# Order of the MoE set-up loads: second-gate rows and final-norm row against the first experts' weights

A Trainium2 kernel in Tile, reviewed for correctness before it was run.

## The reference

~~~python
import jax, jax.numpy as jnp
from jax import lax
import numpy as np
D_MODEL = 1024
BATCH = 1
SEQ = 512
DEPTH = 2
CTX_LEN = 256
GRID_W = 64
HEAD_DIM = 64
ATTN_HEADS = 8
ATTN_KV_HEADS = 2
ATTN_GROUP = ATTN_HEADS // ATTN_KV_HEADS
WINDOW = 128
ATTN_BLOCK = 128
RET_HEADS = 8
RET_DK = 64
RET_DV = 64
RET_CHUNK = 128
FOURIER_GROUPS = 4
FOURIER_DIM = 128
ATTN_WIDTH = ATTN_HEADS * HEAD_DIM
KV_WIDTH = ATTN_KV_HEADS * HEAD_DIM
RET_QK_WIDTH = RET_HEADS * RET_DK
RET_WIDTH = RET_HEADS * RET_DV
FOURIER_WIDTH = FOURIER_GROUPS * FOURIER_DIM
N_BRANCH = 3
IN_WIDTHS = (ATTN_WIDTH, KV_WIDTH, KV_WIDTH, RET_QK_WIDTH, RET_QK_WIDTH, RET_WIDTH, RET_WIDTH, FOURIER_WIDTH, N_BRANCH * D_MODEL)
IN_COLS = sum(IN_WIDTHS)
N_GROUPS = 4
EXPERTS_PER_GROUP = 8
N_EXPERTS = N_GROUPS * EXPERTS_PER_GROUP
TOP_K = 2
EXPERT_HIDDEN = 512
MOE_BLOCK = 128
ROPE_BASE = 10000.0
NORM_EPS = 1e-6
GN_EPS = 1e-5
kernel_name = "hybrid_flow_backbone"
F32 = jnp.float32
def split_points():
    pts, acc = [], 0
    for w in IN_WIDTHS[:-1]:
        acc += w
        pts.append(acc)
    return pts
def rmsnorm(x, g):
    xf = x.astype(F32)
    y = xf * lax.rsqrt(jnp.mean(xf * xf, axis=-1, keepdims=True) + NORM_EPS)
    return (y * g.astype(F32)).astype(x.dtype)
def modulate(h, shift, scale):
    return h * (1.0 + scale) + shift
def rope_table(pos, n_freq):
    inv = ROPE_BASE ** (-jnp.arange(n_freq, dtype=F32) / n_freq)
    ang = pos[:, None] * inv[None, :]
    return jnp.cos(ang), jnp.sin(ang)
def rotate(x, cos, sin):
    f = x.shape[-1] // 2
    x1, x2 = x[..., :f], x[..., f:]
    c = cos[None, :, None, :].astype(x.dtype)
    s = sin[None, :, None, :].astype(x.dtype)
    return jnp.concatenate([x1 * c - x2 * s, x1 * s + x2 * c], axis=-1)
def axial_rope(x, row_cs, col_cs):
    h = x.shape[-1] // 2
    return jnp.concatenate([rotate(x[..., :h], *row_cs), rotate(x[..., h:], *col_cs)], axis=-1)
def window_attention(q, k, v, kc, vc, sink):
    B, N, H, Dh = q.shape
    L = kc.shape[1]
    nb = N // ATTN_BLOCK
    nw = 3 * ATTN_BLOCK
    scale = Dh ** -0.5
    qb = q.reshape(B, nb, ATTN_BLOCK, ATTN_KV_HEADS, ATTN_GROUP, Dh)
    def windows(t):
        tp = jnp.pad(t, ((0, 0), (ATTN_BLOCK, ATTN_BLOCK), (0, 0), (0, 0)))
        tb = tp.reshape(B, nb + 2, ATTN_BLOCK, ATTN_KV_HEADS, Dh)
        return jnp.concatenate([tb[:, :-2], tb[:, 1:-1], tb[:, 2:]], axis=2)
    kw, vw = windows(k), windows(v)
    kpos = jnp.arange(-ATTN_BLOCK, N + ATTN_BLOCK).reshape(nb + 2, ATTN_BLOCK)
    kpos = jnp.concatenate([kpos[:-2], kpos[1:-1], kpos[2:]], axis=1)
    qpos = jnp.arange(N).reshape(nb, ATTN_BLOCK)
    kp = kpos[:, None, :]
    valid = (jnp.abs(qpos[:, :, None] - kp) <= WINDOW) & (kp >= 0) & (kp < N)
    s_loc = jnp.einsum('bnqhgd,bnkhd->bnhgqk', qb, kw).astype(F32) * scale
    s_loc = jnp.where(valid[None, :, None, None], s_loc, -jnp.inf)
    s_ctx = jnp.einsum('bnqhgd,blhd->bnhgql', qb, kc).astype(F32) * scale
    s_snk = jnp.broadcast_to(sink.astype(F32).reshape(1, 1, ATTN_KV_HEADS, ATTN_GROUP, 1, 1), s_loc.shape[:-1] + (1,))
    p = jax.nn.softmax(jnp.concatenate([s_loc, s_ctx, s_snk], axis=-1), axis=-1).astype(v.dtype)
    o = (jnp.einsum('bnhgqk,bnkhd->bnqhgd', p[..., :nw], vw)
         + jnp.einsum('bnhgql,blhd->bnqhgd', p[..., nw:nw + L], vc))
    return o.reshape(B, N, H * Dh)
def context_attention(q, k, v, sink):
    B, L, H, Dh = q.shape
    qg = q.reshape(B, L, ATTN_KV_HEADS, ATTN_GROUP, Dh)
    s = jnp.einsum('bqhgd,bkhd->bhgqk', qg, k).astype(F32) * (Dh ** -0.5)
    s_snk = jnp.broadcast_to(sink.astype(F32).reshape(1, ATTN_KV_HEADS, ATTN_GROUP, 1, 1), s.shape[:-1] + (1,))
    p = jax.nn.softmax(jnp.concatenate([s, s_snk], axis=-1), axis=-1)[..., :L].astype(v.dtype)
    o = jnp.einsum('bhgqk,bkhd->bqhgd', p, v)
    return o.reshape(B, L, H * Dh)
def fourier_mix(u):
    B, N, _ = u.shape
    ug = u.astype(F32).reshape(B, N, FOURIER_GROUPS, FOURIER_DIM)
    z = jnp.fft.fft2(ug, axes=(1, 3), norm='ortho')
    return jnp.real(z).reshape(B, N, FOURIER_WIDTH).astype(u.dtype)
def retention_chunked(q, k, v, lg, s0, inclusive):
    B, N, H, dk = q.shape
    dv = v.shape[-1]
    nc = N // RET_CHUNK
    qc = q.astype(F32).reshape(B, nc, RET_CHUNK, H, dk)
    kc = k.astype(F32).reshape(B, nc, RET_CHUNK, H, dk)
    vc = v.astype(F32).reshape(B, nc, RET_CHUNK, H, dv)
    i = jnp.arange(RET_CHUNK)
    diff = i[:, None] - i[None, :]
    mask = (diff >= 0) if inclusive else (diff > 0)
    dec = jnp.where(mask[None], jnp.exp(jnp.where(mask, diff, 0).astype(F32)[None] * lg[:, None, None]), 0.0)
    inner = jnp.einsum('bcihd,bcjhd->bchij', qc, kc) * dec[None, None]
    o_inner = jnp.einsum('bchij,bcjhe->bcihe', inner, vc)
    fi = i.astype(F32)
    zeta = jnp.exp((RET_CHUNK - 1 - fi)[:, None] * lg[None, :])
    u = jnp.einsum('bcjhd,jh,bcjhe->bchde', kc, zeta, vc)
    g_chunk = jnp.exp(RET_CHUNK * lg)[None, :, None, None]
    def step(s, u_c):
        return g_chunk * s + u_c, s
    _, s_prev = lax.scan(step, s0.astype(F32), jnp.moveaxis(u, 1, 0))
    s_prev = jnp.moveaxis(s_prev, 0, 1)
    xi = jnp.exp((fi + 1.0)[:, None] * lg[None, :])
    o_cross = jnp.einsum('bcihd,ih,bchde->bcihe', qc, xi, s_prev)
    return (o_inner + o_cross).reshape(B, N, H, dv)
def context_states(k, v, lg_f, lg_b):
    L = k.shape[1]
    m = jnp.arange(L, dtype=F32)
    w_f = jnp.exp((L - 1 - m)[:, None] * lg_f[None, :])
    w_b = jnp.exp(m[:, None] * lg_b[None, :])
    kf, vf = k.astype(F32), v.astype(F32)
    s_f = jnp.einsum('blhd,lh,blhe->bhde', kf, w_f, vf)
    s_b = jnp.einsum('blhd,lh,blhe->bhde', kf, w_b, vf)
    return s_f, s_b
def bidir_retention(q, k, v, lg_f, lg_b, s_f, s_b):
    flip = lambda t: jnp.flip(t, axis=1)
    o_f = retention_chunked(q, k, v, lg_f, s_f, True)
    o_b = flip(retention_chunked(flip(q), flip(k), flip(v), lg_b, s_b, False))
    return o_f + o_b
def retention_out(o, g):
    B, T = o.shape[0], o.shape[1]
    mu = jnp.mean(o, axis=-1, keepdims=True)
    var = jnp.mean(jnp.square(o - mu), axis=-1, keepdims=True)
    on = ((o - mu) * lax.rsqrt(var + GN_EPS)).reshape(B, T, RET_WIDTH)
    return (jax.nn.silu(g.astype(F32)) * on).astype(g.dtype)
def token_mixer(hc, hl, w_in, sink, dec_f, dec_b, w_ba, w_bf, w_br, w_out, row_cs, col_cs, ret_cs, need_ctx):
    B, L, _ = hc.shape
    h = jnp.concatenate([hc, hl], axis=1)
    T = h.shape[1]
    proj = h @ w_in
    qa, ka, va, qr, kr, vr, gr, fu, gates = jnp.split(proj, split_points(), axis=-1)
    qa = qa.reshape(B, T, ATTN_HEADS, HEAD_DIM)
    ka = ka.reshape(B, T, ATTN_KV_HEADS, HEAD_DIM)
    va = va.reshape(B, T, ATTN_KV_HEADS, HEAD_DIM)
    qr = qr.reshape(B, T, RET_HEADS, RET_DK)
    kr = kr.reshape(B, T, RET_HEADS, RET_DK) * (RET_DK ** -0.5)
    vr = vr.reshape(B, T, RET_HEADS, RET_DV)
    oa_l = window_attention(axial_rope(qa[:, L:], row_cs, col_cs), axial_rope(ka[:, L:], row_cs, col_cs),
                            va[:, L:], ka[:, :L], va[:, :L], sink)
    of_l = fourier_mix(fu[:, L:])
    lg_f = jax.nn.log_sigmoid(dec_f.astype(F32))
    lg_b = jax.nn.log_sigmoid(dec_b.astype(F32))
    s_f, s_b = context_states(kr[:, :L], vr[:, :L], lg_f, lg_b)
    or_l = bidir_retention(rotate(qr[:, L:], *ret_cs), rotate(kr[:, L:], *ret_cs), vr[:, L:], lg_f, lg_b, s_f, s_b)
    if need_ctx:
        zero = jnp.zeros_like(s_f)
        oa = jnp.concatenate([context_attention(qa[:, :L], ka[:, :L], va[:, :L], sink), oa_l], axis=1)
        of = jnp.concatenate([fourier_mix(fu[:, :L]), of_l], axis=1)
        orr = jnp.concatenate([bidir_retention(qr[:, :L], kr[:, :L], vr[:, :L], lg_f, lg_b, zero, zero), or_l], axis=1)
        g_r, g_m = gr, gates
    else:
        oa, of, orr = oa_l, of_l, or_l
        g_r, g_m = gr[:, L:], gates[:, L:]
    ret = retention_out(orr, g_r)
    ga, gf, gt = jnp.split(jax.nn.sigmoid(g_m), 3, axis=-1)
    y = (ga * (oa @ w_ba) + gf * (of @ w_bf) + gt * (ret @ w_br)) @ w_out
    if need_ctx:
        return y[:, :L], y[:, L:]
    return None, y
def expert_ffn(xb, e, w_g, w_u, w_d):
    return (jax.nn.silu(xb @ w_g[e]) * (xb @ w_u[e])) @ w_d[e]
def hier_moe(h, w_rg, b_rg, w_re, b_re, w_g, w_u, w_d):
    T, D = h.shape
    hf = h.astype(F32)
    lg_grp = hf @ w_rg.astype(F32) + b_rg.astype(F32)
    p_grp = jax.nn.softmax(lg_grp, axis=-1)
    grp = jnp.argmax(lg_grp, axis=-1)
    pg = jnp.take_along_axis(p_grp, grp[:, None], axis=1)
    lg_e = (hf @ w_re.astype(F32) + b_re.astype(F32)).reshape(T, N_GROUPS, EXPERTS_PER_GROUP)
    lg_in = jnp.take_along_axis(lg_e, grp[:, None, None], axis=1)[:, 0]
    top_v, top_i = lax.top_k(lg_in, TOP_K)
    w = pg * jax.nn.softmax(top_v, axis=-1)
    flat_e = (grp[:, None] * EXPERTS_PER_GROUP + top_i).reshape(-1).astype(jnp.int32)
    flat_w = w.reshape(-1)
    A = T * TOP_K
    flat_tok = jnp.repeat(jnp.arange(T, dtype=jnp.int32), TOP_K)
    order = jnp.argsort(flat_e)
    se, st, sw = flat_e[order], flat_tok[order], flat_w[order]
    counts = jnp.zeros((N_EXPERTS,), jnp.int32).at[flat_e].add(1)
    pcounts = (counts + MOE_BLOCK - 1) // MOE_BLOCK * MOE_BLOCK
    start = jnp.cumsum(counts) - counts
    pend = jnp.cumsum(pcounts)
    pstart = pend - pcounts
    dest = pstart[se] + jnp.arange(A, dtype=jnp.int32) - start[se]
    n_blocks = -(-A // MOE_BLOCK) + N_EXPERTS
    P = n_blocks * MOE_BLOCK
    buf_tok = jnp.full((P,), T, jnp.int32).at[dest].set(st)
    buf_w = jnp.zeros((P,), F32).at[dest].set(sw)
    blk_e = jnp.minimum(jnp.searchsorted(pend, jnp.arange(n_blocks, dtype=jnp.int32) * MOE_BLOCK, side='right'), N_EXPERTS - 1)
    h_pad = jnp.concatenate([h, jnp.zeros((1, D), h.dtype)], axis=0)
    xb = h_pad[buf_tok].reshape(n_blocks, MOE_BLOCK, D)
    y = lax.map(lambda a: expert_ffn(a[0], a[1], w_g, w_u, w_d), (xb, blk_e))
    out = jnp.zeros((T + 1, D), F32).at[buf_tok].add(y.reshape(P, D).astype(F32) * buf_w[:, None])
    return out[:T].astype(h.dtype)
def setup_inputs(seed: int = 0) -> dict:
    key = jax.random.key(seed)
    ks = jax.random.split(key, 24)
    D = D_MODEL
    nrm = lambda k, shape, s: jax.random.normal(k, shape, F32) * s
    base_logit = jnp.asarray(np.log(2.0 ** (5 + np.arange(RET_HEADS)) - 1.0).astype(np.float32))
    return {
        'x': nrm(ks[0], (BATCH, SEQ, D), 1.0),
        'c': nrm(ks[1], (BATCH, D), 1.0),
        'ctx': nrm(ks[2], (BATCH, CTX_LEN, D), 1.0),
        'c_ctx': nrm(ks[3], (D,), 1.0),
        'norm_mix': 1.0 + nrm(ks[4], (DEPTH, D), 0.05),
        'norm_ffn': 1.0 + nrm(ks[5], (DEPTH, D), 0.05),
        'w_ada': nrm(ks[6], (DEPTH, D, 6 * D), 0.5 * D ** -0.5),
        'b_ada': nrm(ks[7], (DEPTH, 6 * D), 0.02),
        'w_in': nrm(ks[8], (DEPTH, D, IN_COLS), D ** -0.5),
        'attn_sink': nrm(ks[9], (DEPTH, ATTN_HEADS), 0.5),
        'ret_decay_fwd': base_logit[None, :] + nrm(ks[10], (DEPTH, RET_HEADS), 0.1),
        'ret_decay_bwd': base_logit[None, :] + nrm(ks[11], (DEPTH, RET_HEADS), 0.1),
        'w_branch_attn': nrm(ks[12], (DEPTH, ATTN_WIDTH, D), ATTN_WIDTH ** -0.5),
        'w_branch_fourier': nrm(ks[13], (DEPTH, FOURIER_WIDTH, D), FOURIER_WIDTH ** -0.5),
        'w_branch_ret': nrm(ks[14], (DEPTH, RET_WIDTH, D), RET_WIDTH ** -0.5),
        'w_out': nrm(ks[15], (DEPTH, D, D), D ** -0.5),
        'w_router_group': nrm(ks[16], (DEPTH, D, N_GROUPS), D ** -0.5),
        'b_router_group': nrm(ks[17], (DEPTH, N_GROUPS), 0.01),
        'w_router_expert': nrm(ks[18], (DEPTH, D, N_EXPERTS), D ** -0.5),
        'b_router_expert': nrm(ks[19], (DEPTH, N_EXPERTS), 0.01),
        'w_exp_gate': nrm(ks[20], (DEPTH, N_EXPERTS, D, EXPERT_HIDDEN), D ** -0.5),
        'w_exp_up': nrm(ks[21], (DEPTH, N_EXPERTS, D, EXPERT_HIDDEN), D ** -0.5),
        'w_exp_down': nrm(ks[22], (DEPTH, N_EXPERTS, EXPERT_HIDDEN, D), EXPERT_HIDDEN ** -0.5),
        'norm_final': 1.0 + nrm(ks[23], (D,), 0.05),
    }
def reference(x, c, ctx, c_ctx, norm_mix, norm_ffn, w_ada, b_ada, w_in, attn_sink, ret_decay_fwd, ret_decay_bwd,
              w_branch_attn, w_branch_fourier, w_branch_ret, w_out, w_router_group, b_router_group,
              w_router_expert, b_router_expert, w_exp_gate, w_exp_up, w_exp_down, norm_final):
    B, N, D = x.shape
    L = ctx.shape[1]
    ROWS = N // GRID_W
    row = jnp.repeat(jnp.arange(ROWS, dtype=F32), GRID_W)
    col = jnp.tile(jnp.arange(GRID_W, dtype=F32), ROWS)
    row_cs = rope_table(row, HEAD_DIM // 4)
    col_cs = rope_table(col, HEAD_DIM // 4)
    ret_cs = rope_table(jnp.arange(N, dtype=F32), RET_DK // 2)
    xc, xl = ctx, x
    for l in range(DEPTH):
        need_ctx = l < DEPTH - 1
        mod_l = (jax.nn.silu(c) @ w_ada[l] + b_ada[l])[:, None, :]
        mod_c = (jax.nn.silu(c_ctx) @ w_ada[l] + b_ada[l])[None, None, :]
        sh1_l, sc1_l, g1_l, sh2_l, sc2_l, g2_l = jnp.split(mod_l, 6, axis=-1)
        sh1_c, sc1_c, g1_c, sh2_c, sc2_c, g2_c = jnp.split(mod_c, 6, axis=-1)
        hl = modulate(rmsnorm(xl, norm_mix[l]), sh1_l, sc1_l)
        hc = modulate(rmsnorm(xc, norm_mix[l]), sh1_c, sc1_c)
        yc, yl = token_mixer(hc, hl, w_in[l], attn_sink[l], ret_decay_fwd[l], ret_decay_bwd[l],
                             w_branch_attn[l], w_branch_fourier[l], w_branch_ret[l], w_out[l],
                             row_cs, col_cs, ret_cs, need_ctx)
        xl = xl + g1_l * yl
        hl2 = modulate(rmsnorm(xl, norm_ffn[l]), sh2_l, sc2_l)
        moe_args = (w_router_group[l], b_router_group[l], w_router_expert[l], b_router_expert[l],
                    w_exp_gate[l], w_exp_up[l], w_exp_down[l])
        if need_ctx:
            xc = xc + g1_c * yc
            hc2 = modulate(rmsnorm(xc, norm_ffn[l]), sh2_c, sc2_c)
            h2 = jnp.concatenate([hc2, hl2], axis=1)
            f = hier_moe(h2.reshape(-1, D), *moe_args).reshape(B, L + N, D)
            xc = xc + g2_c * f[:, :L]
            xl = xl + g2_l * f[:, L:]
        else:
            f = hier_moe(hl2.reshape(-1, D), *moe_args).reshape(B, N, D)
            xl = xl + g2_l * f
    return rmsnorm(xl, norm_final)
_drawn_inputs = setup_inputs
def setup_inputs(seed=0):
    import zlib
    import numpy as np
    out = dict(_drawn_inputs(seed))
    spreads = {}
    factors = {'attn_sink': 25.303, 'b_router_group': 35.15, 'b_router_expert': 6.661}
    for name, (base, spread) in spreads.items():
        noise = np.random.default_rng([zlib.crc32(name.encode()), seed]).standard_normal(out[name].shape)
        drawn = base * np.exp(spread * noise) if base else spread * noise
        out[name] = __import__('jax').numpy.asarray(drawn.astype(out[name].dtype))
    for name, factor in factors.items():
        out[name] = (out[name] * factor).astype(out[name].dtype)
    return out
~~~

## The kernel before

This version deadlocked:

~~~text
DeadlockException: Deadlock detected!
Tile g2_2882_17726 (needed by I-17772, InstDMACopy from kernel.py::914) is waiting for a slot of tag 'c8' of pool 'big' (bufs=20); all of that tag's slots are held by w_d_2855_17634, w_d_2856_17636, w_d_2887_17745, w_d_2888_17747, w_d_2893_17757, w_d_2894_17759, w_gu_2851_17626, w_gu_2852_17628, w_gu_2853_17630, w_gu_2854_17632, w_gu_2883_17737, w_gu_2884_17739, w_gu_2885_17741, w_gu_2886_17743, w_gu_2889_17749, w_gu_2890_17751, w_gu_2891_17753, w_gu_2892_17755, xl_2716_16834, xl_2717_16835.
If the tiles on a line above must be live at the same time, raise bufs= for their tag or give some of them another tag.
  line 1315, in kernel: nc = build(arrays)
  line 1309, in build: with tile.TileContext(nc, schedule_with_timeline_sim=True) as tc:
~~~

Parts that the change does not touch are left out, as marked.

~~~python
import math
from contextlib import ExitStack
import numpy as np
import concourse.bass as bass
import concourse.tile as tile
from concourse import mybir
from concourse._compat import with_exitstack
F32 = mybir.dt.float32
R32 = mybir.dt.float32r
I32 = mybir.dt.int32
U32 = mybir.dt.uint32
AF = mybir.ActivationFunctionType
OP = mybir.AluOpType
AX = mybir.AxisListType
ET = mybir.EngineType
PSUM = bass.MemoryType.PSUM
DRAM = bass.MemoryType.DRAM
D = 1024
NT = 6
SYNC = mybir.DependencyInfo(mybir.DependencyClass.Sync, mybir.DependencyReason.DATA)
T = 768
NE = 32
NEG = -1.0e30
BIG = 4194304.0
NSL = (1, 2)
SLOTS = ([4, 1, 5] + [4] * 3 + [3] * 5 + [2] * 18 + [1] * 3, [2, 2, 1] + [3] * 3 + [2] * 11 + [1] * 15)
# ... lines 27 to 40 left out
def blast(ap, n):
    k = len(ap.shape)
    return ap.unsqueeze(k).broadcast_to(list(ap.shape) + [n])
@with_exitstack
def tile_backbone(ctx: ExitStack, tc: tile.TileContext, a: dict, out: bass.AP, stop=None, dbg=None):
    nc = tc.nc
    PE, ACT, DVE, POOL, SP = nc.tensor, nc.scalar, nc.vector, nc.gpsimd, nc.sync
    big = ctx.enter_context(tc.tile_pool(name="big", bufs=20))
    raws = ctx.enter_context(tc.tile_pool(name="raws", bufs=4))
    hls = ctx.enter_context(tc.tile_pool(name="hls", bufs=3))
    w2 = ctx.enter_context(tc.tile_pool(name="w2", bufs=7))
    cst = ctx.enter_context(tc.tile_pool(name="cst", bufs=1))
    sm = ctx.enter_context(tc.tile_pool(name="sm", bufs=2))
    psmm = ctx.enter_context(tc.tile_pool(name="psmm", bufs=3, space=PSUM))
    pssc = ctx.enter_context(tc.tile_pool(name="pssc", bufs=2, space=PSUM))
    pstr = ctx.enter_context(tc.tile_pool(name="pstr", bufs=2, space=PSUM))
    psov = ctx.enter_context(tc.tile_pool(name="psov", bufs=1, space=PSUM))
    drp = ctx.enter_context(tc.tile_pool(name="drp", bufs=1, space=DRAM))
# ... lines 59 to 62 left out
    def unit(name, dtype=F32, n=2048):
        return big.tile([128, n], dtype, name=nm(name), tag="c8")
    def W2(name, n=512, dtype=F32):
        return w2.tile([128, n], dtype, name=nm(name), tag="w2")
    def ps(pool, tag):
        return pool.tile([128, 512], F32, name=nm(tag), tag=tag)
# ... lines 69 to 76 left out
    def small(n, name, dtype=F32, bufs=2):
        return sm.tile([128, n], dtype, name=nm(name), tag=name, bufs=bufs)
    def const(n, name, src=None, dtype=F32):
        t = cst.tile([128, n], dtype, name=name)
# ... lines 81 to 83 left out
    mod_d = drp.tile([2, 2, 6144], F32, name="mod_d")
    h2_d = [drp.tile([2 * n, 512], F32, name=f"h2_d{n}") for n in (768, 512)]
    y_d = [drp.tile([4 * n, 512], F32, name=f"y_d{n}") for n in (768, 512)]
    x_d = drp.tile([512, 1024], F32, name="x_d")
# ... lines 88 to 98 left out
    cs = cst.tile([128, 8 * 32], F32, name="cs", tag="V_")
# ... lines 100 to 142 left out
    def ada_now(l, q):
# ... lines 144 to 146 left out
        row = cst.tile([128, 512], F32, name=nm("arow"), tag="arow")
# ... lines 148 to 150 left out
    def ada_steps():
        for l, q in ((0, 1), (0, 2), (1, 0), (1, 1)):
            row = cst.tile([128, 512], F32, name=nm("arow"), tag="arow")
# ... lines 154 to 161 left out
        row = cst.tile([128, 512], F32, name=nm("arow"), tag="arow")
# ... lines 163 to 185 left out
    def split_load(src):
        r = raws.tile([128, 512], F32, name=nm("raw"), tag="raw")
        SP.dma_start(r, src)
        hl = hls.tile([128, 2, 512], R32, name=nm("hl"), tag="hl")
# ... lines 190 to 214 left out
    def proj(l, ft, segs):
        w = [split_load(a["w_in"][l, ft, hh]).rearrange("p w (k c) -> p w k c", k=4) for hh in range(2)]
        res = [psm() for _ in segs]
        for hh in range(2):
            for o, (h, lo, n) in list(zip(res, segs))[::-1 if l == 0 else 1]:
                for k in range(4):
                    kc = hh * 4 + k
# ... lines 222 to 253 left out
    SWAP = [(i + 16) % 32 for i in range(32)]
# ... lines 255 to 287 left out
    def decay_logs(l):
        dec = small(16, "dec", bufs=1)
        SP.dma_start(dec, bcast_rows(a["dec"][l:l + 1], 16))
        lg = cst.tile([128, 16], F32, name=f"lg{l}", tag="lg")
# ... lines 292 to 297 left out
        lgp = cst.tile([128, 8], F32, name=f"lgp{l}", tag="lgp")
        log_sigmoid(lgp, decp, 8)
        g128 = cst.tile([128, 8], F32, name=f"g128{l}", tag="g128")
        ACT.activation(g128, lgp, AF.Exp, scale=128.0)
        Z = cst.tile([128, 16], F32, name=f"Z{l}", tag="Z")
# ... lines 303 to 306 left out
        sink = cst.tile([128, 8], F32, name=f"sink{l}", tag="sink")
        SP.dma_start(sink, bcast_rows(a["sink"][l:l + 1], 8))
        nsink = cst.tile([128, 8], F32, name=f"nsink{l}", tag="nsink")
        DVE.tensor_scalar(nsink, sink, -1.0, None, op0=OP.mult)
        return lg, lgp, g128, Z, sink, nsink
    def decay_tables(lg, lgp):
# ... lines 313 to 317 left out
        XI = misc[:, 1024:2048].rearrange("p (g d i) -> p g d i", g=4, d=2)
# ... lines 319 to 328 left out
    def layer(l, xt_l, xt_c):
        full = l == 0
        NS = NSL[l]
        TL = [0, 1, 2, 3, 4, 5] if full else [2, 3, 4, 5]
        TN = len(TL) * 128
# ... lines 334 to 340 left out
        CA, SA = rope[:, T1_CA:T1_CA + 512], rope[:, T1_SA:T1_SA + 512]
        CR, SR = rope[:, T1_CR:T1_CR + 512], rope[:, T1_SR:T1_SR + 512]
# ... lines 343 to 385 left out
        def ret_chain(p, st):
# ... lines 387 to 389 left out
            SD = rb[:, 0:1536].rearrange("p (h t i) -> p h t i", h=2, t=6)
# ... lines 391 to 487 left out
        def att(k, g, qt):
            q = q_ap(g)
            S = sa[k % len(sa)][:, 0:1280].rearrange("p (h n) -> p h n", h=2)
            PT = pa[k % 2][:, 0:1280].rearrange("p (u q) -> p u q", q=128)
# ... lines 492 to 496 left out
            W = nk * 128
# ... lines 498 to 577 left out
        def fou(g, fu, t2):
            fb = unit("fb")
            CF = t2[:, T2_CF:T2_CF + 256]
            def seg(u, N, o0, o1, tc_, talt, trow, c_):
                M = N // 2
                nt = M // 128
                fold = fb[:, o0:o0 + N].rearrange("p (w n) -> p w n", w=2)
                AB = fb[:, o1:o1 + N].rearrange("p (t w c) -> p t w c", t=nt, w=2)
# ... lines 586 to 658 left out
        tiles += [(22 + g, qsegs, lambda r, g=g: fou_take(fus[g], r)) for g in (0, 1)]
        with tc.manual_schedule(engines={ET.PE}):
            attention(proj_pieces(l, tiles), 4 * len(tiles))
        o_tiles("F")
# ... lines 663 to 695 left out
                    yC_ = [unit("yCH", R32), unit("yCL", R32)]
                    yC = [[u[:, d * 256:d * 256 + 256] for d in range(8)] for u in yC_]
            for d in range(8):
                gp = ahead.pop(0) if ahead else gates(bi, d)
                w = split_load(a["w_br"][l, bi, d]).rearrange("p w (k c) -> p w k c", k=4)
                srcs = ([(True, 256, yc), (False, 512, yl)] if full else [(False, 512, yl)])
                for sg, (cx_, n, yacc) in zip(gp, srcs):
                    p = psm()
                    for k in range(4):
                        PE.matmul(p[:, 0:n], w[:, 0, k, :], o_ap(b, 0, k, cx_), start=k == 0, stop=False)
                        PE.matmul(p[:, 0:n], w[:, 0, k, :], o_ap(b, 1, k, cx_), start=False, stop=False)
                        PE.matmul(p[:, 0:n], w[:, 1, k, :], o_ap(b, 0, k, cx_), start=False, stop=k == 3)
                    y = yacc[d]
                    if bi == 0:
                        DVE.tensor_tensor(y, sg, p[:, 0:n], op=OP.mult)
                    else:
                        DVE.tensor_tensor(sg, sg, p[:, 0:n], op=OP.mult)
                        POOL.tensor_tensor(y, y, sg, op=OP.add)
                    if bi == 2:
                        dst = yC if cx_ else yHL
                        split_to(dst[0][d], dst[1][d], y)
        xl_ = [unit("xl"), unit("xl")]
        xt = {2 + i: xl_[i // 2][:, (i % 2) * 1024:(i % 2) * 1024 + 1024] for i in range(4)}
        g1_ = unit("g1")
        g1 = [g1_[:, 0:1024], g1_[:, 1024:2048]]
        mod_bcast(g1[0], l, 0, 2)
        if full:
            mod_bcast(g1[1], l, 1, 2)
            xc_ = unit("xc")
            for i in range(2):
                xt[i] = xc_[:, i * 1024:i * 1024 + 1024]
                SP.dma_start(xt[i], a["ctx"][i * 128:i * 128 + 128, :])
        for i in range(4):
            SP.dma_start(xt[2 + i], (a["x"] if full else x_d)[i * 128:i * 128 + 128, :])
        m2_ = [unit("m2a"), unit("m2b")]
        m2 = [[u[:, 0:1024], u[:, 1024:2048]] for u in m2_]
        for st in range(2 if full else 1):
            mod_bcast(m2[0][st], l, st, 4)
            mod_bcast(m2[1][st], l, st, 3)
        wr = cst.tile([128, 8, 40], F32, name=f"wr{l}", tag="wr")
        SP.dma_start(wr, a["w_r"][l])
        br = cst.tile([128, 40], F32, name=f"br{l}", tag="br")
        SP.dma_start(br, bcast_rows(a["b_r"][l:l + 1], 40))
        POH = cst.tile([128, 3, NT, NE], F32, name=f"POH_{l}", tag="arow")
        P1, OH1, OH2 = (POH[:, i] for i in range(3))
        Vs = cst.tile([128, NT, NS, 3], F32, name=f"Vs_{l}", tag="Vs_")
        pw = cst.tile([128, 4, NT], F32, name=f"pw_{l}", tag="pw_")
        Ms = cst.tile([128, NE], F32, name=f"Ms_{l}", tag="Ms_")
        DVE.memset(Ms, 0.0)
        def norm2(t):
            st = 1 if t < 2 else 0
            x = xt[t]
            hb = unit("hb")
            h2, hT = hb[:, 0:1024], hb[:, 1024:2048]
            s2, ss = small(2, "s2"), small(1, "ss")
            ACT.activation(hT[:, 0:768], x[:, 0:768], AF.Square, accum_out=s2[:, 0:1])
            yield
            ACT.activation(hT[:, 768:1024], x[:, 768:1024], AF.Square, accum_out=s2[:, 1:2])
            DVE.tensor_tensor(ss, s2[:, 0:1], s2[:, 1:2], op=OP.add)
            DVE.tensor_scalar(ss, ss, 1.0 / D, 1e-6, op0=OP.mult, op1=OP.add)
            rsqrt(ss, ss, 1)
            for hf, E in ((0, DVE), (1, POOL)):
                cs_ = slice(hf * 512, hf * 512 + 512)
                DVE.scalar_tensor_tensor(h2[:, cs_], x[:, cs_], ss, m2[0][st][:, cs_], op0=OP.mult, op1=OP.mult)
                E.tensor_tensor(h2[:, cs_], h2[:, cs_], m2[1][st][:, cs_], op=OP.add)
            r0 = (t - TL[0]) * 256
            POOL.dma_start(h2_d[l][r0:r0 + 256, :].rearrange("(p h) c -> p (h c)", h=2), h2)
            yield
            for hf in range(2):
                tp = pst()
                for k in range(4):
                    PE.transpose(tp[:, k * 128:k * 128 + 128], h2[:, hf * 512 + k * 128:hf * 512 + k * 128 + 128], ident)
                ACT.copy(hT[:, hf * 512:hf * 512 + 512], tp)
            rp = pso()
            for k in range(8):
                PE.matmul(rp[:, 0:40], hT[:, k * 128:k * 128 + 128], wr[:, k, :], start=k == 0, stop=k == 7)
            lgt = small(40, "lgt")
            DVE.tensor_tensor(lgt, rp[:, 0:40], br, op=OP.add)
            g8, gi, gf = small(8, "g8"), small(8, "gi", U32), small(1, "gf")
            DVE.max(g8, lgt[:, 0:8])
            DVE.max_index(gi, g8, lgt[:, 0:8])
            DVE.tensor_copy(gf, gi[:, 0:1])
            ng, se, e4 = small(1, "ng"), small(1, "se"), small(4, "e4")
            DVE.tensor_scalar(ng, g8[:, 0:1], -1.0, None, op0=OP.mult)
            ACT.activation(e4, lgt[:, 0:4], AF.Exp, bias=ng, accum_out=se)
            pen = small(4, "pen")
            DVE.tensor_scalar(pen, iota0[:, 0:4], gf, -1.0, op0=OP.is_equal, op1=OP.add)
            DVE.tensor_scalar(pen, pen, -NEG, None, op0=OP.mult)
            lm = small(32, "lm")
            DVE.tensor_tensor(lm.rearrange("p (g e) -> p g e", g=4), lgt[:, 8:40].rearrange("p (g e) -> p g e", g=4),
                              blast(pen, 8), op=OP.add)
            m8, mi, mf = small(8, "m8"), small(8, "mi", U32), small(2, "mf")
            DVE.max(m8, lm)
            DVE.max_index(mi, m8, lm)
            DVE.tensor_copy(mf, mi[:, 0:2])
            oh1, oh2 = OH1[:, t, :], OH2[:, t, :]
            DVE.tensor_scalar(oh1, iota0, mf[:, 0:1], None, op0=OP.is_equal)
            DVE.tensor_scalar(oh2, iota0, mf[:, 1:2], None, op0=OP.is_equal)
            M = small(32, "M")
            DVE.tensor_tensor(M, oh1, oh2, op=OP.add)
            Mt[t] = M
            yield
            pp = pso()
            PE.matmul(pp[:, 0:32], tri, M, start=True, stop=False)
            PE.matmul(pp[:, 0:32], ones, Ms, start=False, stop=True)
            DVE.tensor_tensor(P1[:, t, :], pp[:, 0:32], M, op=OP.mult)
            DVE.tensor_tensor(Ms, Ms, M, op=OP.add)
            ow = small(64, "ow", bufs=1).rearrange("p (k e) -> p k e", k=2)
            DVE.tensor_tensor(ow, POH[:, 1:3, t, :], bmid(P1[:, t, :], 2), op=OP.mult)
            DVE.tensor_reduce(pw[:, 0:2, t], ow, axis=AX.X, op=OP.add)
            n0, e2, wa, wb = small(1, "n0"), small(1, "e2"), pw[:, 2, t:t + 1], pw[:, 3, t:t + 1]
            DVE.tensor_scalar(n0, m8[:, 0:1], -1.0, None, op0=OP.mult)
            ACT.activation(e2, m8[:, 1:2], AF.Exp, bias=n0)
            DVE.scalar_tensor_tensor(wa, e2, 1.0, se, op0=OP.add, op1=OP.mult)
            DVE.reciprocal(wa, wa)
            DVE.tensor_tensor(wb, wa, e2, op=OP.mult)
            DVE.tensor_copy(Vs[:, t, :, 0], tok2[:, t - TL[0]:t - TL[0] + 1].broadcast_to([128, NS]))
            DVE.tensor_scalar(Vs[:, t, :, 1], oh2[:, 0:NS], 2.0 * TN, None, op0=OP.mult)
            DVE.tensor_scalar(Vs[:, t, :, 2], oh1[:, 0:NS], wa, None, op0=OP.mult)
            DVE.scalar_tensor_tensor(Vs[:, t, :, 2], oh2[:, 0:NS], wb, Vs[:, t, :, 2], op0=OP.mult, op1=OP.add)
        def wout(qd):
            wq = [unit("wqH", R32).rearrange("p (k c) -> p k c", k=8), unit("wqL", R32).rearrange("p (k c) -> p k c", k=8)]
            for k2 in range(4):
                r = raws.tile([128, 512], F32, name=nm("raw"), tag="raw")
                SP.dma_start(r, a["w_out"][l, qd, k2])
                r3 = r.rearrange("p (k c) -> p k c", k=2)
                ks = slice(k2 * 2, k2 * 2 + 2)
                split_to(wq[0][:, ks, :], wq[1][:, ks, :], r3)
            return wq
        def mix(qd, wq, t):
            H, Lo = yC if t < 2 else yHL
            tsl = slice((t if t < 2 else t - 2) * 128, (t if t < 2 else t - 2) * 128 + 128)
            p = psm()
            for k in range(8):
                PE.matmul(p[:, 0:256], H[k][:, tsl], wq[0][:, k, :], start=k == 0, stop=False)
                PE.matmul(p[:, 0:256], Lo[k][:, tsl], wq[0][:, k, :], start=False, stop=False)
                PE.matmul(p[:, 0:256], H[k][:, tsl], wq[1][:, k, :], start=False, stop=k == 7)
            tmp = W2("yo", 256)
            cs_ = slice(qd * 256, qd * 256 + 256)
            DVE.tensor_tensor(tmp, p[:, 0:256], g1[1 if t < 2 else 0][:, cs_], op=OP.mult)
            POOL.tensor_tensor(xt[t][:, cs_], xt[t][:, cs_], tmp, op=OP.add)
        for qd in range(2):
            wq = wout(qd)
            for t in TL:
                mix(qd, wq, t)
        queue = []
        def wload(e, parts=range(6)):
            res = []
            for j in parts:
                n, j = ("w_gu", j) if j < 4 else ("w_d", j - 4)
                src = a[n][l, e:e + 1] if isinstance(e, int) else a[n][l, bass.ds(e, 1)]
                src = src[0, j // 2] if n == "w_gu" else src[0]
                t = unit(n)
                d = SP.dma_start(t, src[:, (j % 2) * 2048:(j % 2) * 2048 + 2048])
                if len(queue) >= 4:
                    tc.add_manual_dep(d.ins, queue[-4].ins.name, SYNC,
                                      reason="few transfers of weights stand before a gather")
                queue.append(d)
                res.append(t)
            return res
        def choose(t):
            pp, ck = pso(), small(32, "ck", bufs=1)
            PE.matmul(pp[0:32, 0:32], ones[:, 0:32], Ms, start=True, stop=False)
            PE.matmul(pp[0:32, 0:32], ones[:, 0:32], Mt[t], start=False, stop=True)
            DVE.tensor_scalar(ck[0:32], pp[0:32, 0:32], -1.0, None, op0=OP.mult)
            c8, ci, cf, cn = small(8, "g8"), small(8, "gi", U32), small(1, "cf", bufs=1), small(1, "cn", I32, bufs=1)
            DVE.max(c8[0:32], ck[0:32, NS:32])
            DVE.max_index(ci[0:32], c8[0:32], ck[0:32, NS:32])
            DVE.tensor_copy(cf[0:32], ci[0:32, 0:1])
            DVE.tensor_scalar(cf[0:32], cf[0:32], float(NS), None, op0=OP.add)
            DVE.tensor_copy(cn[0:32], cf[0:32])
            return cf[0:32], cn
        Mt = {}
        wq2 = [wout(2), wout(3)]
        early = 0
        first = wload(0, range(early))
        g = {}
        for i in range(len(TL) + 2):
            if i < len(TL):
                t = TL[i]
                mix(2, wq2[0], t)
                g[i] = norm2(t)
                next(g[i])
                mix(3, wq2[1], t)
                next(g[i])
            if 0 <= i - 1 < len(TL):
                next(g[i - 1])
            if i >= 2:
                next(g[i - 2], None)
            if i == (4 if full else 3):
                cf, cn = choose(TL[i - 1])
            n = 6 if i == len(TL) - 1 else early
            first += wload(0, range(early, n))
            early = n
        if dbg is not None and stop == f"x{l}":
            for t in TL:
                SP.dma_start(dbg[1 if t < 2 else 0, :, (t if t < 2 else t - 2) * 1024:][:, 0:1024], xt[t])
            SP.dma_start(dbg[2, :, 0:192], P1.rearrange("p t e -> p (t e)"))
            return None
        perm, g2u = unit("perm"), unit("g2")
        few = nc.values_load(cn[0:1, 0:1], engines=[ET.SP], min_val=0, max_val=NE - 1)
        first = [first] + [wload(e) for e in list(range(1, NS)) + [few]]
        t0 = TL[0]
        NP = len(TL)
        PR = cst.tile([128, NT, NE], F32, name=f"PR_{l}", tag="wr")
        V = cst.tile([128, NT, NE, 3], F32, name=f"V_{l}", tag="V_")
        ts = slice(t0, 6)
        DVE.tensor_copy(V[:, ts, :, 0], blast(tok2[:, 0:NP], NE))
        rk = cst.tile([128, 4, NE], F32, name=f"rk_{l}", tag="rk_")
        order, rank, over, boff = (rk[:, i, :] for i in range(4))
        oi = cst.tile([128, NE + 8], I32, name=f"oi_{l}", tag="oi_")
        xgs = []
        for _ in range(3):
            t = hls.tile([128, 2, 512], F32, name=nm("xg"), tag="hl")
            POOL.memset(t, 0.0)
            xgs += [t[:, 0, :], t[:, 1, :]]
        if not full:
            nf = g2u[:, 1024:2048]
            SP.dma_start(nf, bcast_rows(a["nfin"], 1024))
        g2 = {}
        for j, sz in enumerate((64, 32)):
            w = sz * 8
            o = (0, 1024)[j] if full else (0, 512)[j]
            g2[sz] = [g2u[:, o + st * w:o + st * w + w] for st in range(2 if full else 1)]
            for st in range(2 if full else 1):
                for q in range(128 // sz):
                    SP.dma_start(g2[sz][st][q * sz:q * sz + sz, :],
                                 bcast_rows(mod_d[l, st:st + 1, 5120 + q * w:5120 + q * w + w], w, sz))
        def slots(ohs, sz, Ve):
            nb, nq = len(ohs), 128 // sz
            m = 64.0 / sz
            ip = pso()
            for b in range(nb):
                for i in range(NP):
                    for q in range(nq):
                        PE.matmul(ip[q * sz:q * sz + sz, b * 4:b * 4 + 3], ohs[b][:, i * sz:i * sz + sz], Ve(t0 + i),
                                  start=i == 0, stop=i == NP - 1, skip_group_check=True)
            iv = ip[:, 0:nb * 4].rearrange("p (b w) -> p b w", b=nb)
            e0, gfl = small(3, "e0")[:, 0:nb], small(3, "gfl")[:, 0:nb]
            gd, ws = small(6, "gd", I32, bufs=6), small(9, "wsl", bufs=6)
            gi, di = gd[:, 0:nb], gd[:, 3:3 + nb]
            j = sz == 32
            DVE.tensor_scalar(e0, iv[:, :, 0], 0.0, BIG, op0=OP.is_equal, op1=OP.mult)
            DVE.tensor_scalar(gfl, iv[:, :, 0], m, hbm2[:, j:j + 1], op0=OP.mult, op1=OP.add)
            DVE.tensor_tensor(gfl, gfl, e0, op=OP.add)
            DVE.tensor_copy(gi, gfl)
            DVE.scalar_tensor_tensor(di, iv[:, :, 1], m, gfl, op0=OP.mult, op1=OP.add)
            DVE.tensor_copy(ws[:, 0:nb], iv[:, :, 2])
            if full:
                DVE.tensor_scalar(ws[:, 3:3 + nb], iv[:, :, 0], 514.0, None, op0=OP.is_ge)
                DVE.tensor_scalar(ws[:, 6:6 + nb], ws[:, 3:3 + nb], -1.0, 1.0, op0=OP.mult, op1=OP.add)
            return gi, di, ws.rearrange("p (w b) -> p b w", w=3)
        nx = [0]
        def gather(gi, b, sz):
            xg = xgs[nx[0] % 6][:, 0:sz * 8]
            nx[0] += 1
            POOL.indirect_dma_start(out=xg, out_offset=None, in_=h2_d[l].rearrange("r (a c) -> (r a) c", c=sz * 8),
                                    in_offset=bass.IndirectOffsetOnAxis(ap=gi[:, b:b + 1], axis=0),
                                    bounds_check=128 // sz * TN - 1, oob_is_err=False)
            return xg
        def hot(col, o, sz):
            oh = W2("oh", NP * sz)
            DVE.scalar_tensor_tensor(oh.rearrange("p (t s) -> p t s", t=NP), blast(col, sz), -1.0 * o,
                                     bmid(iota1[:, 0:sz], NP), op0=OP.add, op1=OP.is_equal)
            return oh
        def prep(r):
            n = SLOTS[l][r]
            col = (P1 if r < NS else PR)[:, t0:6, r]
            res = []
            for sz, os_ in ((64, range(0, n // 2 * 64, 64)), (32, [n // 2 * 64] * (n % 2))):
                if len(os_):
                    gi, di, ws = slots([hot(col, o, sz) for o in os_], sz, lambda t: (Vs if r < NS else V)[:, t, r, :])
                    res += [(gather(gi, b, sz), sz, di[:, b:b + 1], ws[:, b, :]) for b in range(len(os_))]
            return res
        scat = []
        pc = pso()
        PE.matmul(pc[0:32, 0:1], Ms, ones[:, 0:1], start=True, stop=True, skip_group_check=True)
        PE.matmul(pc[0:32, 4:36], ones[:, 0:32], Ms, start=True, stop=True, skip_group_check=True)
        kc, kr, gt, rc = perm[0:32, 0:2], perm[0:32, 32:64], perm[0:32, 64:96], perm[0:32, 2:3]
        DVE.tensor_scalar(kc[:, 1:2], tok2[0:32, 0:1], -0.5, 32.0, op0=OP.mult, op1=OP.add)
        DVE.tensor_copy(kr, kcon[0:32, 0, :])
        for r in range(NS):
            DVE.tensor_scalar(kr[:, 0:r + 1], kr[:, 0:r + 1], 2.0 ** 20, None, op0=OP.add)
            DVE.tensor_scalar(kc[0:r + 1, 1:2], kc[0:r + 1, 1:2], 2.0 ** 20, None, op0=OP.add)
        ev, cc, bp = perm[0:32, 3:4], perm[0:32, 4:5], perm[0:32, 192:225]
        DVE.tensor_scalar(ev, tok2[0:32, 0:1], 0.5, -1.0, op0=OP.mult, op1=OP.add)
        DVE.tensor_scalar(bp[:, 0:32], iota0[0:32], cf, 2.0 ** 19, op0=OP.is_equal, op1=OP.mult)
        DVE.tensor_scalar(bp[:, 32:33], ev, cf, 2.0 ** 19, op0=OP.is_equal, op1=OP.mult)
        DVE.tensor_tensor(kr, kr, bp[:, 0:32], op=OP.add)
        DVE.tensor_tensor(kc[:, 1:2], kc[:, 1:2], bp[:, 32:33], op=OP.add)
        DVE.scalar_tensor_tensor(kc[:, 0:1], pc[0:32, 0:1], 32.0, kc[:, 1:2], op0=OP.mult, op1=OP.add)
        DVE.scalar_tensor_tensor(kr, pc[0:32, 4:36], 32.0, kr, op0=OP.mult, op1=OP.add)
        DVE.tensor_scalar(gt, kr, kc[:, 0:1], None, op0=OP.is_gt)
        DVE.tensor_reduce(rc, gt, axis=AX.X, op=OP.add)
        DVE.tensor_copy(cc, pc[0:32, 0:1])
        rr = perm[0:32, 96:192]
        DVE.tensor_scalar(rr[:, 0:32], iota0[0:32], rc, ev, op0=OP.is_equal, op1=OP.mult)
        DVE.tensor_scalar(rr[:, 32:64], ident[0:32, 0:32], rc, None, op0=OP.mult)
        DVE.tensor_scalar(rr[:, 64:96], iota0[0:32], rc, cc, op0=OP.is_equal, op1=OP.mult)
        pr = pso()
        PE.matmul(pr[:, 0:96], ones[0:32, :], rr, start=True, stop=True)
        DVE.tensor_copy(oi[:, 0:32], pr[:, 0:32])
        DVE.tensor_copy(rk[:, 0:3, :], pr[:, 0:96].rearrange("p (k e) -> p k e", k=3))
        pre = [prep(r) for r in range(NS)]
        w12 = perm[:, 256:640].rearrange("p (k t e) -> p k t e", k=2, t=6)[:, :, ts]
        OH = POH[:, 1:3, ts]
        sh = [128, 2, NP, NE]
        pos = pw[:, 0:2, ts]
        rt2 = small(12, "rt").rearrange("p (k t) -> p k t", k=2)[:, :, ts]
        DVE.tensor_tensor(w12, OH, rank.unsqueeze(1).unsqueeze(1).broadcast_to(sh), op=OP.mult)
        DVE.tensor_reduce(rt2, w12, axis=AX.X, op=OP.add)
        DVE.tensor_tensor(OH, iota0.unsqueeze(1).unsqueeze(1).broadcast_to(sh), blast(rt2, NE), op=OP.is_equal)
        for dst, w in ((PR[:, ts], pos), (V[:, ts, :, 2], pw[:, 2:4, ts])):
            DVE.tensor_tensor(w12, OH, blast(w, NE), op=OP.mult)
            DVE.tensor_tensor(dst, w12[:, 0], w12[:, 1], op=OP.add)
        DVE.tensor_scalar(V[:, ts, :, 1], OH[:, 1], 2.0 * TN, None, op0=OP.mult)
        DVE.tensor_tensor(over, over, kcon[:, 1 + l, :], op=OP.subtract)
        xb = perm[:, 640:640 + 384].rearrange("p (e j) -> p e j", j=12)
        DVE.tensor_tensor(xb, blast(over, 12), bmid(i64[:, 0:12], 32), op=OP.is_gt)
        DVE.tensor_reduce(over, xb, axis=AX.X, op=OP.add)
        DVE.tensor_copy(boff, kcon[:, 1 + l, :])
        tot = small(1, "tot")
        DVE.tensor_reduce(tot, over, axis=AX.X, op=OP.add)
        DVE.tensor_copy(oi[:, 32:33], tot)
        def take(xg, sz):
            nj, nq = sz // 16, 128 // sz
            tp = pst()
            for j in range(nj):
                PE.transpose(tp[:, j * 128:j * 128 + 128], xg[:, j * 128:j * 128 + 128], ident)
            xT = W2("xT", sz * 8)
            xv = xT.rearrange("p (q j s) -> p q j s", q=nq, j=nj)
            tv = tp[:, 0:nj * 128].rearrange("p (j q s) -> p q j s", j=nj, q=nq)
            ACT.copy(xv[:, 0:nq // 2], tv[:, 0:nq // 2])
            DVE.tensor_copy(xv[:, nq // 2:], tv[:, nq // 2:])
            return xT
        def hidden(xT, sz, wg):
            nq, n = 128 // sz, sz * 8
            p1 = psm()
            for k in range(8):
                w = wg[k // 2][:, (k % 2) * 1024:(k % 2) * 1024 + 1024]
                for q in range(nq):
                    PE.matmul(p1[q * sz:q * sz + sz, 0:n], xT[:, k * sz:k * sz + sz], w[:, q * n:q * n + n],
                              start=k == 0, stop=k == 7, skip_group_check=True)
            pv = p1[:, 0:n].rearrange("p (s w c) -> p s w c", w=2, c=128)
            sg = W2("act", n // 2)
            sv = sg.rearrange("p (s c) -> p s c", c=128)
            ACT.activation(sv, pv[:, :, 0, :], AF.Silu)
            DVE.tensor_tensor(sv, sv, pv[:, :, 1, :], op=OP.mult)
            return sg
        def turn(sg, sz):
            n = sz * 4
            tp = pst()
            for j in range(n // 128):
                PE.transpose(tp[:, j * 128:j * 128 + 128], sg[:, j * 128:j * 128 + 128], ident)
            aT = W2("aT", n)
            DVE.tensor_copy(aT, tp[:, 0:n])
            return aT
        def give(aT, sz, wd, di, ws):
            nq, n, ns = 128 // sz, sz * 8, sz // 32
            p2 = psm()
            for k in range(4):
                q_, j = k // ns, k % ns
                w = wd[k // 2][:, (k % 2) * 1024:(k % 2) * 1024 + 1024]
                for q in range(nq):
                    PE.matmul(p2[q * sz:q * sz + sz, 0:n], aT[:, j * 128 + q_ * sz:j * 128 + q_ * sz + sz],
                              w[:, q * n:q * n + n], start=k == 0, stop=k == 3, skip_group_check=True)
            y = raws.tile([128, 512], F32, name=nm("y"), tag="raw")[:, 0:n]
            g = g2[sz][0]
            if full:
                g = W2("g2s", n)
                ACT.activation(g, g2[sz][1], AF.Copy, scale=ws[:, 2:3])
                DVE.scalar_tensor_tensor(g, g2[sz][0], ws[:, 1:2], g, op0=OP.mult, op1=OP.add)
            DVE.scalar_tensor_tensor(y, p2[:, 0:n], ws[:, 0:1], g, op0=OP.mult, op1=OP.mult)
            s = POOL.indirect_dma_start(out=y_d[l].rearrange("r (a c) -> (r a) c", c=n),
                                        out_offset=bass.IndirectOffsetOnAxis(ap=di, axis=0),
                                        in_=y, in_offset=None, bounds_check=256 // sz * TN - 1, oob_is_err=False)
            for o in scat:
                tc.declare_no_dep(s.ins, o.ins, reason="each row of y is one slot's")
            scat.append(s)
        seq, rest = list(range(NS + 1)), list(range(NS + 1, NE))
        while rest:
            seq.append(rest.pop())
            if rest and len(seq) > NS + 3:
                seq.append(rest.pop(0))
        last, xT = None, None
        pre += [prep(r) for r in seq[NS:2]]
        for i, r in enumerate(seq):
            w = first[i] if i <= NS else wload(nc.values_load(oi[0:1, r:r + 1], engines=[ET.SP], min_val=0, max_val=NE - 1))
            wg, wd = w[:4], w[4:]
            blocks = pre.pop(0)
            if max(2, NS) <= i + 2 < NE:
                pre.append(prep(seq[i + 2]))
            for j, (xg, sz, di, ws) in enumerate(blocks):
                if xT is None:
                    xT = take(xg, sz)
                nxt = blocks[j + 1] if j + 1 < len(blocks) else (pre[0][0] if pre else None)
                sg = hidden(xT, sz, wg)
                aT = turn(*last[:2]) if last else None
                xT = take(*nxt[:2]) if nxt else None
                if last:
                    give(aT, *last[1:])
                last = (sg, sz, wd, di, ws)
        give(turn(*last[:2]), *last[1:])
        if full:
            decay[1] = decay_logs(1)
            decay[1] = decay[1], decay_tables(*decay[1][0:2])
        left = nc.values_load(oi[0:1, 32:33], min_val=0, max_val=2 * TN // 64)
        with tc.If(left > 0):
            with tc.For_i(0, left, 1):
                m8, mi, mf = small(8, "m8"), small(8, "mi", U32), small(2, "mf")
                sel, tmp = small(32, "sel", bufs=1), small(32, "M")
                DVE.max(m8, over)
                DVE.max_index(mi, m8, over)
                DVE.tensor_copy(mf[:, 0:1], mi[:, 0:1])
                DVE.tensor_scalar(sel, iota0, mf[:, 0:1], None, op0=OP.is_equal)
                DVE.tensor_tensor(over, over, sel, op=OP.subtract)
                eo = small(2, "eo")
                for j, v in enumerate((order, boff)):
                    DVE.tensor_tensor(tmp, v, sel, op=OP.mult)
                    DVE.tensor_reduce(eo[:, j:j + 1], tmp, axis=AX.X, op=OP.add)
                DVE.scalar_tensor_tensor(boff, sel, 64.0, boff, op0=OP.mult, op1=OP.add)
                DVE.tensor_copy(oi[:, 33:34], eo[:, 0:1])
                w = wload(nc.values_load(oi[0:1, 33:34], engines=[ET.SP], min_val=0, max_val=NE - 1))
                wg, wd = w[:4], w[4:]
                cols = W2("cols")
                vt = cols[:, 0:192].rearrange("p (t e) -> p t e", t=6)[:, ts]
                vc = cols[:, 192:192 + 18].rearrange("p (t w) -> p t w", w=3)
                pcol = cols[:, 216:222]
                for v, dst in ((PR[:, ts], pcol[:, ts]), (V[:, ts, :, 1], vc[:, ts, 1]), (V[:, ts, :, 2], vc[:, ts, 2])):
# ... lines 1125 to 1166 left out
def _consts():
# ... lines 1168 to 1201 left out
    CA = np.concatenate([rc, rc, cc, cc] * 2)
    SA = np.concatenate([-rs, rs, -cs_, cs_] * 2)
    CR = np.concatenate([qc[:16], qc[:16], qc[16:], qc[16:]] * 2)
    SR = np.concatenate([-qs[:16], qs[:16], -qs[16:], qs[16:]] * 2)
# ... lines 1206 to 1234 left out
def _layout(i):
    f = np.float32
    A = {k: np.asarray(v) for k, v in i.items()}
# ... lines 1238 to 1253 left out
    QA, KA, VA, QR, KR, VR, GR, FU, GT = 0, 512, 640, 768, 1280, 1792, 2304, 2816, 3328
# ... lines 1255 to 1298 left out
def build(arrays, stop=None):
# ... lines 1300 to 1302 left out
    for name, v in arrays.items():
        aps[name] = nc.dram_tensor(f"in_{name}_dram", v.shape, mybir.dt.from_np(v.dtype), kind="ExternalInput").ap()
    out = nc.dram_tensor("out_0_dram", (512, 1024), F32, kind="ExternalOutput").ap()
    dbg = None
    if stop is not None:
        dbg = nc.dram_tensor("dbg", (4, 128, 6144), F32, kind="ExternalOutput").ap()
# ... lines 1309 to 1318 left out
~~~

## The change

The build had stopped because the `g2` tile could not get a slot of tag `c8` while the weights of the first experts of layer 1 held the pool. The change moves the register load of `few` and the `wload` calls for the experts in `list(range(1, NS)) + [few]` below the transfers that fill `g2u`. The gate rows and the final norm row then take their slot before these prefetched weights do. The weights still start ahead of routing, so they should overlap the ranking and the gathers.

~~~diff
--- before.py
+++ after.py
@@ -892,10 +892,8 @@
                 SP.dma_start(dbg[1 if t < 2 else 0, :, (t if t < 2 else t - 2) * 1024:][:, 0:1024], xt[t])
             SP.dma_start(dbg[2, :, 0:192], P1.rearrange("p t e -> p (t e)"))
             return None
         perm, g2u = unit("perm"), unit("g2")
-        few = nc.values_load(cn[0:1, 0:1], engines=[ET.SP], min_val=0, max_val=NE - 1)
-        first = [first] + [wload(e) for e in list(range(1, NS)) + [few]]
         t0 = TL[0]
         NP = len(TL)
         PR = cst.tile([128, NT, NE], F32, name=f"PR_{l}", tag="wr")
         V = cst.tile([128, NT, NE, 3], F32, name=f"V_{l}", tag="V_")
@@ -920,8 +918,10 @@
             for st in range(2 if full else 1):
                 for q in range(128 // sz):
                     SP.dma_start(g2[sz][st][q * sz:q * sz + sz, :],
                                  bcast_rows(mod_d[l, st:st + 1, 5120 + q * w:5120 + q * w + w], w, sz))
+        few = nc.values_load(cn[0:1, 0:1], engines=[ET.SP], min_val=0, max_val=NE - 1)
+        first = [first] + [wload(e) for e in list(range(1, NS)) + [few]]
         def slots(ohs, sz, Ve):
             nb, nq = len(ohs), 128 // sz
             m = 64.0 / sz
             ip = pso()
~~~

## The check

The check is the build for the chip, then a run in the instruction-level simulator with its race detector on. The run must end, and the outputs must be finite and agree with the reference within bounds. The ways it can end:

A. it passes
B. a data race: two accesses to the same memory (SBUF, PSUM or DRAM) that nothing orders, a PSUM bank conflict among them
C. a semaphore race: a wait that different increments can meet, or an increment or clear that is not ordered with a wait and can change what the wait sees
D. deadlock or hang: instructions wait on each other for ever, whether the build finds the cycle, the simulator stops, or the run times out
E. NaN or inf turns up in an output or on the way
F. wrong values: finite, but they differ from the reference by more than the check allows
G. a read of memory that was never written or still holds another tile's data, or an access out of bounds
H. the build refuses the kernel: no space, an operand or instruction that the hardware rules do not allow, or a check of the builder such as low-precision accumulation
I. the chip stops the program with an error

## The review, before the run

The risk is slots of pool `big`, which has `bufs=20` and one tag, `c8`. A tile takes its slot at its first write, and tiles of a tag are first written in code order.

**Layer 0 (`NS = 1`).** Long-lived tiles are `xl` (2) and `xc` (1). Then come expert 0 (6), `g2` (1), the `few` expert (6) and `perm` (1). That is 17, so it fits. Later `wload` calls wait for expert 0, which can run by then.

**Layer 1 (`NS = 2`).** The old message shows what is held at this point: two `xl` tiles and 18 weight tiles. The `hb`, `wq`, `m2` and `g1` tiles had been released, so only `xl` lives on from earlier. First writes in the new order:
- `xl`: 2.
- `first += wload(0, ...)`: 6, running total 8.
- `g2u`, by `SP.dma_start(nf, ...)`: 1, total 9.
- `wload(1)`: 6, total 15.
- `wload(few)`: 6, total 21, one above 20.
- `perm`, first written by `DVE.tensor_scalar(kc[:, 1:2], ...)`: total 22.

`perm, g2u = unit("perm"), unit("g2")` stands above the loads, but that call takes no slot. The first write of `perm` is still below the moved `wload` line. The sixth tile of `few` must therefore wait for a release, and `perm` waits behind it.

**Can anything be released?** `g2` is read in `give`, and `xl` had later users when the old build stalled. The first release must come from expert 0's `w_gu` tiles, once `hidden` has used them. `hidden` needs `take`, `take` needs `gather`, and `gather` needs the indices from `slots`.

For `r < NS`, `prep` reads `P1` and `Vs`, which do not touch `perm`. But `slots` begins with `ip = pso()`. Going by its name, `pso()` draws from `psov`, which has `bufs=1`. In code order the `pc` and `pr` tiles come before that `ip`.
- `pc` is read by `DVE.scalar_tensor_tensor(kc[:, 0:1], pc[0:32, 0:1], ...)`, by the `kr` line and by `DVE.tensor_copy(cc, pc[0:32, 0:1])`. All three write into `perm`, so `pc` cannot be released before `perm` has a slot.
- `pr` needs `rr`, which lies in `perm`, and needs the bank of `pc`.
- `ip` of `prep(0)` needs the bank after `pr`.

The cycle is: `few`'s last `w_d` tile waits for an expert 0 tile; expert 0 waits for `ip`; `ip` waits for `pc` and `pr`; these wait for `perm`; `perm` waits behind that `w_d` tile. Reordering other ready work cannot open it, since the order within a tag is fixed. The move cures only the tile that the message named; demand is still two slots over.

**Checked and found safe.**
- `few` reads `cn` (`bufs=1`), and nothing writes it between the old and new places.
- In layer 1 `g2[64]` takes columns 0:512, `g2[32]` takes 512:768 and `nf` takes 1024:2048, so they do not overlap.
- The manual dependencies on `queue[-4]` keep the order of the weight transfers and point backward only.
- `xgs` uses pool `hls` with three tiles for `bufs=3`, and its order is unchanged.
- Shapes, dtypes and arithmetic are untouched. Values, races and NaN matter only if the build ends.

The least trusted place is the moved line `first = [first] + [wload(e) for e in list(range(1, NS)) + [few]]` in layer 1, standing before the first write of `perm`. A cure must place the first write of `perm` before these loads and also fit 22 tiles. With `perm` first, the `few` loads could wait for expert 0 without closing a cycle.

Chances: A 3%, B 0.5%, C 0.5%, D 94%, E 0.3%, F 0.7%, G 0.3%, H 0.5%, I 0.2%.

Forecast: D.

## The result

The version deadlocked.

~~~text
DeadlockException: Deadlock detected!
Tile w_d_2897_17777 (needed by I-17778, InstDMACopy from kernel.py::849) is waiting for a slot of tag 'c8' of pool 'big' (bufs=20); all of that tag's slots are held by g2_2882_17726, w_d_2855_17634, w_d_2856_17636, w_d_2890_17763, w_d_2891_17765, w_d_2896_17775, w_gu_2851_17626, w_gu_2852_17628, w_gu_2853_17630, w_gu_2854_17632, w_gu_2886_17755, w_gu_2887_17757, w_gu_2888_17759, w_gu_2889_17761, w_gu_2892_17767, w_gu_2893_17769, w_gu_2894_17771, w_gu_2895_17773, xl_2716_16834, xl_2717_16835.
If the tiles on a line above must be live at the same time, raise bufs= for their tag or give some of them another tag.
  line 1315, in kernel: nc = build(arrays)
  line 1309, in build: with tile.TileContext(nc, schedule_with_timeline_sim=True) as tc:
~~~

## The repair

A later version passed the same check. Against the failing version:

~~~diff
--- before.py
+++ after.py
@@ -914,19 +914,19 @@
         for j, sz in enumerate((64, 32)):
             w = sz * 8
             o = (0, 1024)[j] if full else (0, 512)[j]
             g2[sz] = [g2u[:, o + st * w:o + st * w + w] for st in range(2 if full else 1)]
             for st in range(2 if full else 1):
                 for q in range(128 // sz):
                     SP.dma_start(g2[sz][st][q * sz:q * sz + sz, :],
                                  bcast_rows(mod_d[l, st:st + 1, 5120 + q * w:5120 + q * w + w], w, sz))
         few = nc.values_load(cn[0:1, 0:1], engines=[ET.SP], min_val=0, max_val=NE - 1)
-        first = [first] + [wload(e) for e in list(range(1, NS)) + [few]]
+        first = [first] + [wload(e) for e in range(1, NS)] + [wload(few, range(6 if full else 4))]
         def slots(ohs, sz, Ve):
             nb, nq = len(ohs), 128 // sz
             m = 64.0 / sz
             ip = pso()
             for b in range(nb):
                 for i in range(NP):
                     for q in range(nq):
                         PE.matmul(ip[q * sz:q * sz + sz, b * 4:b * 4 + 3], ohs[b][:, i * sz:i * sz + sz], Ve(t0 + i),
                                   start=i == 0, stop=i == NP - 1, skip_group_check=True)
@@ -1074,18 +1074,20 @@
             scat.append(s)
         seq, rest = list(range(NS + 1)), list(range(NS + 1, NE))
         while rest:
             seq.append(rest.pop())
             if rest and len(seq) > NS + 3:
                 seq.append(rest.pop(0))
         last, xT = None, None
         pre += [prep(r) for r in seq[NS:2]]
         for i, r in enumerate(seq):
+            if i == NS:
+                first[i] += wload(few, range(len(first[i]), 6))
             w = first[i] if i <= NS else wload(nc.values_load(oi[0:1, r:r + 1], engines=[ET.SP], min_val=0, max_val=NE - 1))
             wg, wd = w[:4], w[4:]
             blocks = pre.pop(0)
             if max(2, NS) <= i + 2 < NE:
                 pre.append(prep(seq[i + 2]))
             for j, (xg, sz, di, ws) in enumerate(blocks):
                 if xT is None:
                     xT = take(xg, sz)
                 nxt = blocks[j + 1] if j + 1 < len(blocks) else (pre[0][0] if pre else None)
~~~

## Which parts matter

Each of these was run through the same check:

- only the part of the repair at lines 923 to 923 (from `first = [first] + [wload(e) for e in list(range(1, NS)) + [few]]`) of the failing version: was refused by the build ("IndexError: list index out of range /   line 1310, in build: tile_backbone(tc, aps, out, stop, dbg) /   line 1164, in tile_backbone: xt = layer(l, [xt[t] for t in range(2, 6)], [xt[t] for t in range(2)])")
- only the part of the repair at lines 1083 to 1083 (from `w = first[i] if i <= NS else wload(nc.values_load(oi[0:1, r:r + 1], en`) of the failing version: deadlocked, as before

## Why

**What holds the pool.** The stalled layer is layer 1. The holders are two `xl` tiles, `g2`, two whole experts and five tiles of a third, with no `xc` among them. Only `NS = 2` asks for three experts at this point.

The tag `c8` has 20 slots. In the new order the first writes of the tiles that are still held in layer 1 are:
- `xl_2716` and `xl_2717`: 2.
- Expert 0, `w_gu_2851` to `2854` and `w_d_2855`, `2856`: 6, total 8.
- `g2_2882`: 1, total 9.
- Expert 1, `w_gu_2886` to `2889` and `w_d_2890`, `2891`: 6, total 15.
- The `few` expert, `w_gu_2892` to `2895` and `w_d_2896`: 5, total 20.

The next first write is `w_d_2897`, the sixth tile of `wload(few)`. That is the waiter in the message, and the 20 tiles above are exactly the holders it lists. After it in code order comes `perm`, whose first write is `DVE.tensor_scalar(kc[:, 1:2], ...)`.

**Why no holder goes away.** Waiting for expert 0 is not fatal by itself. It becomes fatal because expert 0 depends on something that stands behind the waiter. The holders come first in code order, then `w_d_2897`, then `perm`, then the work on expert 0.
- `w_d_2897` waits for a tile of expert 0 to be released.
- Expert 0's weights are released after `hidden` and `give`, which need `gather`, which needs indices from `slots`.
- `slots` opens with `ip = pso()`. The tiles `pc` and `pr` come before it through the same call. If that call draws on `psov` (`bufs=1`), `ip` must follow both.
- `pc` is read only by instructions that write `perm`, and `pr` is computed from `rr` in `perm`.
- `perm` waits behind `w_d_2897` in the tag's order.

The failed change gave `g2` its slot and so moved the stall from `g2` to the last `w_d` tile. Demand stayed at 22, two more than the pool has.

**What the repair does.** `wload(few, range(6 if full else 4))` stops the early load at four tiles in layer 1. The count before `perm` is then 2 + 6 + 1 + 6 + 4 = 19, and `perm` takes the 20th slot. Routing can proceed.

The added lines at `if i == NS` load the two missing `w_d` tiles inside the expert loop. If they find the pool full, they wait until `perm` or a tile of expert 0 is released, and that wait now resolves. `SLOTS[1][0]` is 2, so expert 0 has one 64-row block, and its four `w_gu` tiles are free after one `hidden`. This is a cure, not a silenced check: no tile loses a needed lifetime, and the later version passed.

**What the runs of parts show.** The line at 923 alone was refused with an `IndexError`. With four tiles, `wd = w[4:]` is empty, so `wd[k // 2]` in `give` has nothing to index. The inner frame is not printed, so that place is read from the code.

The part at 1083 alone deadlocked as before. `first[i]` already has six entries, so `range(6, 6)` loads nothing. By the count above, the first part breaks the cycle; the second supplies the tiles it postponed.

The position of the `g2` loads is the same in the failing and the repaired version, and so are the manual dependencies on `queue[-4]`.

**Not settled.** The message does not print the wait of `perm` or of the PSUM tiles, and the definition of `pso` is left out above. An early load of five tiles, or `perm` written before the loads, was not run.

## On a chip

Nothing reaches the chip, because the build stops before there is a program. If the same waits were written by hand, the engines would never proceed; the Trainium skill's "Debugging Trainium Hangs" names an unsatisfiable set of dependencies or semaphore waits as a cause of kernel hangs.

## The review in hindsight

The forecast was right, down to the tile: "the sixth tile of `few` must therefore wait for a release, and `perm` waits behind it." The step that decided it was counting first writes rather than `unit()` calls, so that `perm` was placed after the moved loads although its `tile()` call stands before them. Asking next what expert 0 needs before it can release anything turned a full pool into a cycle.

One sentence was too strong: "A cure must place the first write of `perm` before these loads and also fit 22 tiles." The repair does neither. It leaves `perm` after the early loads, shortens those loads to reach 19, and lets the last two `w_d` tiles wait for slots that are released later, such as those of expert 0. The review's following sentence, that late `few` loads could wait without closing a cycle, already contradicted the demand for 22 slots.

The link from `ip` back to `perm` rested on the name `pso` and on `psov` with `bufs=1`; the review marked it as a reading of the name. The message agrees with it but does not show it.

## What to carry to other kernels

When a deadlock over slots is answered by moving a load, recount the whole tag in the order of first writes; the `tile()` call does not fix the place. Here the named tile got its slot and another tile of the tag stalled, because total demand was unchanged. For a prefetch that fills a pool, list what its first release depends on, and keep a slot for every tile on that path that is first written after the prefetch. Splitting a prefetch also needs the code that loads the remainder: half of this repair was refused by the build.
